# A change to a kernel

A Trainium2 kernel in raw Bass. Each change is traced through the code before it is run; then its result is given, and at the end why.

## The inputs

From the reference program:

~~~python
D_MODEL = 1024
BATCH = 1
SEQ = 256
DEPTH = 2
DEC_BATCH = 8
DEC_SEQ = 16
PAST_LEN = 256
CHUNK = 64
N_HEADS = 16
HEAD_DIM = D_MODEL // N_HEADS
D_FF = 2816
CONV_K = 31
N_A = DEPTH // 2
N_B = DEPTH - N_A
N_SUB = 3
ALPHA = float((2 * DEPTH) ** 0.25)
BETA = float((8 * DEPTH) ** -0.25)
Q_BLOCK = 128
LN_EPS = 1e-5
kernel_name = 'yoco_conformer_fox_stream_step'
_drawn_inputs = setup_inputs
def setup_inputs(seed: int = 0) -> dict:
    key = jax.random.key(seed)
    ks = jax.random.split(key, 40)
    n = lambda i, shape, s: jax.random.normal(ks[i], shape, jnp.float32) * s
    D = D_MODEL
    return {
        'x_prompt': n(0, (BATCH, SEQ, D), 1.0),
        'x_sample': n(1, (DEC_BATCH, DEC_SEQ, D), 1.0),
        'cache_conv': n(2, (N_A, DEC_BATCH, CONV_K - 1, D), 0.5),
        'cache_k': n(3, (DEC_BATCH, PAST_LEN, N_HEADS, HEAD_DIM), 1.0),
        'cache_v': n(4, (DEC_BATCH, PAST_LEN, N_HEADS, HEAD_DIM), BETA),
        'cache_logf': jax.nn.log_sigmoid(3.0 + n(5, (DEC_BATCH, PAST_LEN, N_HEADS), 1.0)),
        'c_prompt': n(6, (BATCH, D), 1.0),
        'c_sample': n(7, (DEC_BATCH, D), 1.0),
        'w_ada': n(8, (DEPTH, D, N_SUB * 3 * D), 0.1 * D ** -0.5),
        'b_ada': n(9, (DEPTH, N_SUB * 3 * D), 0.01),
        'ln_g': 1.0 + n(10, (DEPTH, N_SUB, D), 0.01),
        'ln_b': n(11, (DEPTH, N_SUB, D), 0.01),
        'ffn_w_gate': n(12, (DEPTH, 2, D, D_FF), D ** -0.5),
        'ffn_w_up': n(13, (DEPTH, 2, D, D_FF), D ** -0.5),
        'ffn_w_down': n(14, (DEPTH, 2, D_FF, D), BETA * D_FF ** -0.5),
        'pw1_w': n(15, (N_A, D, 2 * D), D ** -0.5),
        'pw1_b': n(16, (N_A, 2 * D), 0.01),
        'dw_w': n(17, (N_A, CONV_K, D), CONV_K ** -0.5),
        'dw_b': n(18, (N_A, D), 0.01),
        'conv_ln_g': 1.0 + n(19, (N_A, D), 0.01),
        'conv_ln_b': n(20, (N_A, D), 0.01),
        'pw2_w': n(21, (N_A, D, D), BETA * D ** -0.5),
        'pw2_b': n(22, (N_A, D), 0.01),
        'w_ada_kv': n(23, (D, 2 * D), 0.1 * D ** -0.5),
        'b_ada_kv': n(24, (2 * D,), 0.01),
        'w_k': n(25, (D, D), D ** -0.5),
        'w_v': n(26, (D, D), BETA * D ** -0.5),
        'w_f': n(27, (D, N_HEADS), D ** -0.5),
        'b_f': jnp.linspace(1.0, 6.0, N_HEADS, dtype=jnp.float32) + n(28, (N_HEADS,), 0.01),
        'w_q': n(29, (N_B, D, D), D ** -0.5),
        'w_o': n(30, (N_B, D, D), BETA * D ** -0.5),
    }
def setup_inputs(seed=0):
    import zlib
    import numpy as np
    out = dict(_drawn_inputs(seed))
    spreads = {}
    factors = {'cache_logf': 8.0,
     'b_ada': 3.721,
     'pw1_b': 5.351,
     'dw_b': 8.0,
     'conv_ln_g': 8.0,
     'conv_ln_b': 8.0,
     'pw2_b': 7.823,
     'b_ada_kv': 3.964}
    for name, (base, spread) in spreads.items():
        noise = np.random.default_rng([zlib.crc32(name.encode()), seed]).standard_normal(out[name].shape)
        drawn = base * np.exp(spread * noise) if base else spread * noise
        out[name] = __import__('jax').numpy.asarray(drawn.astype(out[name].dtype))
    for name, factor in factors.items():
        out[name] = (out[name] * factor).astype(out[name].dtype)
    return out
~~~

## The kernel

This version passes the check below. Parts that the changes do not touch are left out, as marked.

~~~python
from contextlib import ExitStack
import numpy as np
import concourse.bass as bass
from concourse import mybir
F32 = mybir.dt.float32
F32R = mybir.dt.float32r
ALU = mybir.AluOpType
ACT = mybir.ActivationFunctionType
AX = mybir.AxisListType
P = 128
D = 1024
KT = D // P
SEQ = 256
DB, DS = 8, 16
T = SEQ + DB * DS
FF = 2816
FT = FF // P
PAST = 256
H, HD = 16, 64
CK = 31
HIST = CK - 1
QUADS = CK // 4
REST = CK - 4 * QUADS
UROW = HIST + SEQ + DB * (HIST + DS)
UW = UROW + 2
UR = UROW - 2
NG = 1 + DB
# ... lines 28 to 30 left out
RING = 4
# ... lines 32 to 38 left out
U_PW2 = U_PW1 + 2 * KT
# ... lines 40 to 43 left out
U_Q = U_FFN2 + FFN_UNITS
U_O = U_Q + KT
# ... lines 46 to 48 left out
FIRST_CHUNKS = 8
# ... lines 50 to 67 left out
PARTS = ((0, 1), (1, 1), (2, 2), (4, 2), (6, 2))
# ... lines 69 to 74 left out
JOBS = (("p", 0), ("p", 1), ("s", 0), ("p", 2), ("s", 1), ("p", 3), ("s", 2), ("p", 4), ("s", 3), ("p", 5), ("s", 4),
# ... lines 76 to 82 left out
PLACES = (6 * [RAW4] + [GAP_A, GAP_B, GAP_E] + [RAW4] + [GAP_A, GAP_B, GAP_C] + [GAP_D, GAP_F, GAP_E]
# ... lines 84 to 93 left out
PIECE_USES = _piece_uses()
def build_program(nc, W, ADA0, ADA, par_d, con_d, x_d, c_d, conv_d, cw_d, kt_d, v_d, lf_d, wf_d,
                  y_o, kT_o, v_o, lf_o, conv_o, nc_d):
    with ExitStack() as ctx:
        place = [(nc.sbuf_base + 31) // 32 * 32]
        def at(name, shape, offset, dt=F32):
            return nc.alloc_sbuf_tensor_at(name, shape, dt, offset=offset)
        def sb(name, shape, dt=F32):
            n = int(np.prod(shape[1:])) * 4
            o = place[0]
            place[0] += (n + 31) // 32 * 32
            return at(name, shape, o, dt)
        def sem(name):
            return ctx.enter_context(nc.semaphore(name))
        xa = sb("xa", [P, KT, T])
        z = sb("z", [P, KT, T])
        hH = sb("hH", [P, KT, T], F32R)
        hL = sb("hL", [P, KT, T], F32R)
# ... lines 112 to 115 left out
        hid = place[0]
        hidH = sb("hidH", [P, FT, T], F32R)
        hidL = sb("hidL", [P, FT, T], F32R)
        BLK = KT * T * 4
        land = at("land", [P, FIRST_CHUNKS, 2, 4, 256], hid)
        h32 = at("h32", [P, KT, T], hid + 3 * BLK)
        uF = at("uF", [P, KT, UW], hid)
        taps4 = at("taps4", [P, 2, QUADS + 1, P], hid + 4 * KT * UW)
# ... lines 124 to 132 stand in the diff
        kF = at("kF", [P, KT, T], hid + 3 * BLK)
        vS = at("vS", [P, 3, D], hid + 4 * BLK)
        hH_off = hH.manual_sbuf_range[0]
# ... lines 136 to 143 left out
        lf_e = at("lf_e", [H, T], hL_off + 8 * T)
        lf_g = at("lf_g", [H, T], hL_off + 12 * T)
# ... lines 146 to 155 left out
        assert 65536 + 4 * NK <= 2 * FT * T * 4
        par = sb("par", [P, N_PAR])
        con = sb("con", [P, C_SELH])
# ... lines 159 to 164 stand in the diff
        Bm = sb("Bm", [P, 2, KT, NG])
# ... lines 166 to 171 stand in the diff
        zs = sb("zs", [P, T])
        rstd = sb("rstd", [P, T])
        mS = sb("mS", [P, T])
        vC = sb("vC", [P, 3, NB32])
        cS = sb("cS", [P, T])
        sqb = sb("sqb", [P, 2, T])
# ... lines 178 to 184 stand in the diff
        mT = at("mT", [P, NB32, 32], zs.manual_sbuf_range[0])
        vT = at("vT", [P, NB32, 32], sqb.manual_sbuf_range[0])
# ... lines 187 to 189 left out
        ncXH = at("ncXH", [P, NCX], mS.manual_sbuf_range[0], F32R)
        conS = at("conS", [P, N_CONST - C_SELH], sqb.manual_sbuf_range[0])
# ... lines 192 to 204 stand in the diff
        MEAN, VAR, ADB = bank[6], bank[4], bank[7]
        def pcol(name, c=0, n=1):
            a = PAR[name][0]
            return par[:, bass.ds(a + c, n)]
        par_in, wf_in, con_in, x_in, c_in, convc_in, lf_in, conv_out = (sem(n) for n in (
# ... lines 210 to 213 left out
        w_lo = sem("w_lo")
# ... lines 215 to 218 left out
        cact_ok, init_dve, init_pool = sem("cact_ok"), sem("init_dve"), sem("init_pool")
        z_ready = sem("z_ready")
        c_mm, cs_done, xc_done, xcp_done, y0_done = (sem(n) for n in (
            "c_mm", "cs_done", "xc_done", "xcp_done", "y0_done"))
        sq_done, sqs_done, ys_done, mean_ok, var_ok = (sem(n) for n in (
            "sq_done", "sqs_done", "ys_done", "mean_ok", "var_ok"))
        ms_done, sd_done = sem("ms_done"), sem("sd_done")
        vr_done, rs_done, zc_done, zn_done = (sem(n) for n in (
            "vr_done", "rs_done", "zc_done", "zn_done"))
# ... lines 228 to 234 stand in the diff
        prod = [sem(f"prod{i}") for i in range(4)]
        hidh = [sem(f"hidh{i}") for i in range(4)]
        hidl = [sem(f"hidl{i}") for i in range(4)]
# ... lines 238 to 247 stand in the diff
        q_done, qp_done, qbd_done, nc_zero = (sem(n) for n in ("q_done", "qp_done", "qbd_done", "nc_zero"))
        ka_in, va_in, kn_in = sem("ka_in"), sem("va_in"), sem("kn_in")
        sk_in, sv_in = ([sem(f"{n}{i}") for i in range(2)] for n in ("sk_in", "sv_in"))
        turn_mm, turned = sem("turn_mm"), sem("turned")
        s_mm, nm_done, p_done, ri_done, pn_done, t_mm, pt_done, pv_mm, pv_free = (sem(n) for n in (
            "s_mm", "nm_done", "p_done", "ri_done", "pn_done", "t_mm", "pt_done", "pv_mm", "pv_free"))
        y_done = sem("y_done")
        GATE_VEC = [V_L0 + 2, V_L0 + 5, V_L0 + 8, V_L1 + 2, V_L1 + 5, V_L1 + 8]
        MODS = [(-1, 0, V_L0, False), (0, 1, V_L0 + 3, False), (2, 2, V_L0 + 6, False),
                (3, 3, V_KV, True), (3, 3, V_L1, False), (4, 4, V_L1 + 3, False), (5, 5, V_L1 + 6, False)]
        M_S0, M_S1, M_PW2, M_S2, M_KV, M_S3, M_S4, M_O, M_S5 = range(9)
# ... lines 259 to 264 stand in the diff
        B_CONV, B_CONV_GAP, B_PW2_GAP, B_O_GAP = 9, (10, 11, 12), (13, 14, 15), (34, 35)
        def streams(ap):
# ... lines 267 to 271 left out
        def window(ap, q):
            return (ap[:, q:q + SEQ],
                    ap[:, HIST + SEQ:UROW].rearrange("p (b t) -> p b t", b=DB)[:, :, q:q + DS])
# ... lines 275 to 280 left out
        def eaten(q):
# ... lines 282 to 291 stand in the diff
            def w_unit(n, slot, wait=True):
                if wait:
                    sp.wait_ge(w_lo, n - (RING - 1))
# ... lines 295 to 298 left out
            def piece(s, kq):
                place, before = PLACES[s][kq], PIECE_USES[4 * s + kq][1]
# ... lines 301 to 361 left out
            ffn(0)
# ... lines 363 to 382 stand in the diff
                w_units(U_PW1 + RING + RING * i, RING)
# ... lines 384 to 394 left out
            sp.wait_ge(w_used, U_PW2)
            for s, kq in ((0, 2), (0, 3), (1, 0), (1, 1), (1, 2), (1, 3)):
                piece(B_CONV_GAP[s], kq)
            sp.wait_ge(cv_mm, KT - 1)
            for kq in range(1, 4):
# ... lines 400 to 412 stand in the diff
            sp.wait_ge(a_mm, last_in("H", FFN_GAP[1]))
            sp.dma_start(lfS[:, :, 0:PAST], lf_d).then_inc(lf_in, 16)
            w_units(U_K + RING, 2 * RING)
            sp.wait_ge(ncum_done, NG)
            sp.dma_start(nc_d[2], lfA[:]).then_inc(nc_out, 16)
            sp.dma_start(lf_o, lf_n[:]).then_inc(lfo_done, 16)
# ... lines 419 to 467 left out
            for g in range(4):
# ... lines 469 to 479 stand in the diff
                    pool.wait_ge(xa_done, KT * (n + (n == 0)))
                if q == 0:
                    g.tensor_tensor(z[:, 0, :], z[:, 0, :], cS[:], ALU.subtract).then_inc(y0_done, 1)
                else:
                    ks = slice(2 * q, 2 * q + 2)
                    g.tensor_tensor(xa[:, ks, :], xa[:, ks, :], cS[:].unsqueeze(1).to_broadcast([P, 2, T]),
                                    ALU.subtract).then_inc(xcp_done, 1)
            def add_tile(n, k):
# ... lines 488 to 490 left out
                elif k > 2:
                    pool.wait_ge(ys_done, 5 * n + k - 2)
                    g.tensor_tensor(zs[:], zs[:], z[:, k, :], ALU.add).then_inc(ys_done, 1)
            def add_square(n, k):
                pool.wait_ge(sq_done, KT * n + k + 1)
                if k == 1:
                    g.tensor_tensor(sqs[:], sqb[:, 0], sqb[:, 1], ALU.add).then_inc(sqs_done, 1)
                else:
# ... lines 499 to 505 stand in the diff
                    add_square(n, k)
            def modulate(mi):
                n, _, _, kv = MODS[mi]
                dst = kv32 if mi in (3, 4) else h32
                if mi > 0:
                    pool.wait_ge(ab_done, mi)
                for k0, nk in PARTS:
# ... lines 513 to 520 left out
                    g.tensor_tensor(dd, streams(z[:, ks, SEQ:T]),
                                    over_tokens(Am[:, mi % 2, ks, 1:NG], nk), ALU.mult).then_inc(hs1_done, nk)
                    pool.wait_ge(hs1_done, KT * mi + k0 + nk)
                    g.tensor_tensor(dd, dd, over_tokens(Bm[:, mi % 2, ks, 1:NG], nk), ALU.add)\
# ... lines 525 to 532 stand in the diff
            residual(0)
# ... lines 534 to 536 left out
            g.memset(uF[:, :, 0:HIST], 0.0).then_inc(hist_ok, 1)
            g.memset(uF[:, :, UROW:UW], 0.0).then_inc(hist_ok, 1)
            for k in range(KT):
# ... lines 540 to 555 stand in the diff
            sums(3)
            modulate(3)
            pool.wait_ge(f_mm, 1)
            pool.wait_ge(hl_done, 8 * M_KV + 8)
# ... lines 560 to 564 left out
            def block_q(b):
                for hh in range(2):
                    rows = slice(HD * hh, HD * hh + HD)
                    g.tensor_copy(qbd[rows, b % 2, :, DS * hh:DS * hh + DS],
                                  q32[rows, :, SEQ + DS * b:SEQ + DS * b + DS]).then_inc(qbd_done, 1)
                    pool.wait_ge(qbd_done, 2 * b + hh + 1)
            def pair_q(i):
                for hh in range(2):
                    rows = slice(HD * hh, HD * hh + HD)
                    g.tensor_copy(qP[rows, i % 2, hh, :], q32[rows, i, 0:SEQ]).then_inc(qp_done, 1)
# ... lines 575 to 580 stand in the diff
                if i > 1:
# ... lines 582 to 593 left out
        def _(act):
            a = nc.scalar
            def refill(n, slot, wait_used=True):
                if wait_used:
                    act.wait_ge(w_used, n - (RING - 1))
                act.wait_ge(w_in[slot], landed(n, slot))
                a.activation(wH[:, slot, :], raw[:, slot, :], ACT.Copy).then_inc(w_hi, 1)
            def landed(n, slot):
                return 4 * n - 4 * slot + 16
            def shift(n):
                act.wait_ge(c_mm, n + 1)
                a.activation(cS[:], MEAN[:, 0:T], ACT.Copy, scale=float(KT)).then_inc(cs_done, 1)
            def square(n, k):
                if k == 0:
                    act.wait_ge(y0_done, n + 1)
                else:
                    act.wait_ge(z_ready, 2 + KT * n + k + 1)
                if k >= 2:
                    act.wait_ge(sqs_done, 6 * n + max(1, k - 2))
                a.activation(sqb[:, k % 2], z[:, k, :], ACT.Square).then_inc(sq_done, 1)
# ... lines 614 to 680 left out
            split_h(M_S1, 1, h32, hH)
# ... lines 682 to 688 stand in the diff
                a.activation(sg[:, j, :], bank[2 * j + 1][:, 0:T], ACT.Sigmoid,
                             bias=pcol("pw1_b", KT + d)).then_inc(sig_done, 1)
# ... lines 691 to 702 stand in the diff
            a.preload_act_table(ACT.Sqrt)
            mean_square(1, ACT.Silu)
            act.wait_ge(a_mm, last_in("H", B_CONV_GAP))
            for k0, nk in PARTS:
                act.wait_ge(zn_done, KT * 1 + k0 + nk)
                for k in range(k0, k0 + nk):
                    a.activation(h32[:, k, :], z[:, k, :], ACT.Silu, bias=pcol("cln_b", k),
                                 scale=pcol("cln_g", k)).then_inc(silu_done, 1)
                act.wait_ge(silu_done, k0 + nk)
# ... lines 712 to 736 stand in the diff
                    a.activation(kF[:, RING * i + j, :], bank[j][:, 0:T], ACT.Copy).then_inc(kf_done, 1)
                    refill(n + RING, j)
# ... lines 739 to 806 left out
        def _(dve):
            v = nc.vector
            small = [0]
            def step(op):
                small[0] += 1
                op.then_inc(sm_done, 1)
                dve.wait_ge(sm_done, small[0])
            def refill(n, slot):
                dve.wait_ge(w_hi, n + 1)
                v.tensor_tensor(wL[:, slot, :], raw[:, slot, :], wH[:, slot, :].bitcast(F32), ALU.subtract)\
                    .then_inc(w_lo, 1)
# ... lines 818 to 835 left out
            def center(n, k0, nk):
                dve.wait_ge(cs_done, n + 1)
                v.tensor_tensor(xa[:, k0:k0 + nk, :], xa[:, k0:k0 + nk, :],
                                cS[:].unsqueeze(1).to_broadcast([P, nk, T]), ALU.subtract).then_inc(xc_done, 1)
# ... lines 840 to 888 left out
            def prepare_first(pair):
                first_modulation(2 * pair)
                first_modulation(2 * pair + 1)
                dve.wait_ge(a0_mod, 2 * pair + 2)
                ks = slice(2 * pair, 2 * pair + 2)
                shift, scale = mods[:, 2 * pair:2 * pair + 2, :], mods[:, KT + 2 * pair:KT + 2 * pair + 2, :]
                gg = pcol("ln_g", 2 * pair, 2).unsqueeze(2).to_broadcast([P, 2, NG])
                bb = pcol("ln_b", 2 * pair, 2).unsqueeze(2).to_broadcast([P, 2, NG])
                step(v.scalar_tensor_tensor(Am[:, 0, ks], scale, 1.0, gg, ALU.add, ALU.mult))
                step(v.scalar_tensor_tensor(Bm[:, 0, ks], scale, 1.0, bb, ALU.add, ALU.mult))
                v.tensor_tensor(Bm[:, 0, ks], Bm[:, 0, ks], shift, ALU.add).then_inc(ab0_done, 1)
            def prepare(mi):
                _, e, vec, _ = MODS[mi]
                dve.wait_ge(a_mod, 1 + 2 * (vec + 2) - FIRST_CHUNKS // 2)
                shift, scale = mods[:, KT * vec:KT * vec + KT, :], mods[:, KT * vec + KT:KT * vec + 2 * KT, :]
                gg = pcol("ln_g", e * KT, KT).unsqueeze(2).to_broadcast([P, KT, NG])
                bb = pcol("ln_b", e * KT, KT).unsqueeze(2).to_broadcast([P, KT, NG])
                step(v.scalar_tensor_tensor(Am[:, mi % 2], scale, 1.0, gg, ALU.add, ALU.mult))
                step(v.scalar_tensor_tensor(Bm[:, mi % 2], scale, 1.0, bb, ALU.add, ALU.mult))
                v.tensor_tensor(Bm[:, mi % 2], Bm[:, mi % 2], shift, ALU.add).then_inc(ab_done, 1)
# ... lines 909 to 913 left out
            def rest(m, src, hi, lo, k0, nk):
                ks = slice(k0, k0 + nk)
                dve.wait_ge(hh_done, KT * m + k0 + nk)
                v.tensor_tensor(lo[:, ks, :], src[:, ks, :], hi[:, ks, :].bitcast(F32), ALU.subtract)\
                    .then_inc(hl_done, nk)
# ... lines 919 to 921 left out
            def gate(r):
                vec = GATE_VEC[r]
                dve.wait_ge(a_mod, 1 + 2 * (vec + 1) - FIRST_CHUNKS // 2)
                v.tensor_scalar(Gm[:, r % 2], mods[:, KT * vec:KT * vec + KT, :], 1.0,
                                1.0 if r in (1, 4) else 0.5, ALU.add, ALU.mult).then_inc(gm_done, 1)
# ... lines 927 to 952 stand in the diff
                r, n_ln = FFN_SUB[fi], FFN_LN[fi]
# ... lines 954 to 995 left out
            PREP = {0: [1], 1: [2], 2: [3, 4], 3: [5], 4: [6], 5: []}
# ... lines 997 to 1002 left out
            dve.sem_inc(u_done, 2)
            for fi in range(4):
                dve.sem_inc(prod[fi], 2)
            dve.wait_ge(par_in, 16)
            v.memset(eps[:], EPS)
# ... lines 1008 to 1022 stand in the diff
                acc = (total[:, 0:SEQ], total[:, SEQ:T].rearrange("p (b t) -> p b t", b=DB))
                shift = (cS[:, 0:SEQ], cS[:, SEQ:T].rearrange("p (b t) -> p b t", b=DB))
# ... lines 1025 to 1028 left out
                for q in range(REST):
                    w = pcol("dw_rest", KT * q + d)
                    for part in range(2):
                        src = window(uF[:, d], 4 * QUADS + q)[part]
# ... lines 1033 to 1040 left out
            def conv_out_tile(d):
                rest_taps(d)
                dve.wait_ge(cv_mm, d + 1)
                dve.wait_ge(xa_done, KT + d + 1)
                dve.wait_ge(rest_done, 2 * REST * (d + 1))
                v.scalar_tensor_tensor(z[:, d, :], bank[4 + d % 2][:, 0:T], pcol("dw_b", d), (rstd, mS)[d % 2][:],
                                       ALU.add, ALU.add).then_inc(z_ready, 1)
            for d in range(KT):
# ... lines 1049 to 1053 left out
                v.scalar_tensor_tensor(uS, A[:, SEQ:T].rearrange("p (b t) -> p b t", b=DB),
                                       pcol("pw1_b", d), sg[:, j, SEQ:T].rearrange("p (b t) -> p b t", b=DB),
# ... lines 1056 to 1081 stand in the diff
            for n in range(U_K + RING, U_K + 2 * RING):
                refill(n, n % RING)
            dve.wait_ge(f_mm, 1)
            step(v.tensor_scalar(lf_l[:], bank[6][0:H, 0:T], par[0:H, PAR["b_f"][0]:PAR["b_f"][0] + 1], None,
# ... lines 1086 to 1092 stand in the diff
            dve.wait_ge(lf_in, 16)
            step(v.tensor_copy(lfS[:, :, PAST:NK], lf_n[:, SEQ:T].rearrange("h (b t) -> h b t", b=DB)))
# ... lines 1095 to 1170 left out
        def _(pe):
            mm = nc.tensor.matmul
            def tile_w(ring, slot, k):
                return ring[:, slot, k * P:(k + 1) * P]
            def unit(n, slot, out, movH, movL, k0=0, nk=8, start=True, stop=True, ready=None):
                pe.wait_ge(w_lo, n + 1)
                for k in range(nk):
                    if ready is not None and k % 2 == 0:
                        pe.wait_ge(hl_done, KT * ready + k + 2)
                    for q, (w, m) in enumerate(((wH, movH), (wH, movL), (wL, movH))):
# ... lines 1181 to 1205 stand in the diff
                for j in range(4):
                    op = mm(out[32 * j:32 * j + 32, 0:cols], cact[:, k, :], tile[:, cols * j:cols * j + cols],
# ... lines 1208 to 1232 left out
            def shift(n):
                if n == 0:
                    pe.wait_ge(con_in, 32)
                pe.wait_ge(z_ready, 2 + KT * n + 1)
                mm(MEAN[:, 0:T], ones, z[:, 0, :], start=True, stop=True).then_inc(c_mm, 1)
# ... lines 1238 to 1248 left out
            def ffn(fi):
                u, (s, n_up, n_down) = FFN_U[fi], FFN_ADA[fi]
                m = FFN_M[fi]
                def gate_up(i, block=None, half=0):
                    for j in range(2):
                        f, n = 2 * i + j, u + 4 * i + 2 * j
                        pe.wait_ge(prod[fi], f + 1)
                        unit(n, 2 * j, bank[2 * j][:, 0:T], hH, hL)
                        unit(n + 1, 2 * j + 1, bank[2 * j + 1][:, 0:T], hH, hL)
# ... lines 1258 to 1265 stand in the diff
                        gate_up(2 * i + 2, s + i, 1)
                if n_up < 5:
# ... lines 1268 to 1283 left out
            def first_pair(pair):
                for p in (2 * pair, 2 * pair + 1):
                    c = FIRST[p]
                    if p > 1:
                        pe.wait_ge(a0_tv, p - 1)
                    pe.wait_ge(land_in[c], 32)
                    for k in range(KT):
                        op = four_blocks((ADB, MEAN)[p % 2], 64, land[:, c, k // 4, k % 4], k, k == 0, k == KT - 1)
                    op.then_inc(a0_mm, 1)
# ... lines 1293 to 1309 stand in the diff
                op.then_inc(cv_mm, 1)
            for d in range(KT):
                j, n = d % 2, U_PW1 + 2 * d
                if d == 0:
                    lead(U_PW1, hH, hL, M_S1)
# ... lines 1315 to 1342 stand in the diff
            pe.wait_ge(a_tv, FFN_GAP[1][2] + 2)
            for k in range(KT):
                op = mm(bank[6][0:H, 0:T], wf[:, k, :], kv32[:, k, :], start=k == 0, stop=k == KT - 1)
            op.then_inc(f_mm, 1)
# ... lines 1347 to 1458 left out
            for n in range(NJ + 3):
# ... lines 1460 to 1466 left out
                    transposes(n - 1)
# ... lines 1468 to 1474 stand in the diff
    return w.reshape(k, P, n, P).transpose(2, 1, 0, 3)
def _cols(a):
    return np.ascontiguousarray(a.reshape(-1, P).T)
def _weight_stream(i):
# ... lines 1479 to 1484 left out
        for q, (k0, nk) in enumerate(DOWN_K):
            W[u + 2 * FT + q:u + FFN_UNITS:3, :, 0:nk * P] = down[:, :, k0:k0 + nk].reshape(KT, P, nk * P)
    def square(u, w):
        W[u:u + KT] = _tiles(w).reshape(KT, P, UNIT)
# ... lines 1489 to 1501 left out
    taps = np.zeros((4 * QUADS, D), np.float32)
# ... lines 1503 to 1539 left out
    n0 = 256 * FIRST_CHUNKS
# ... lines 1541 to 1574 left out
~~~

## The check

Each version is built for the chip and then run in the instruction-level simulator with its race detector on. The run must end, and the outputs must be finite and agree with the reference within bounds. A version can fail by a data race, a semaphore race, a deadlock, NaN or inf, wrong values, a read of memory that it has not written, or a refusal by the build. The simulator fills memory that was never written with NaN and refuses most reads of bytes that still belong to an earlier tile.

## Change 1, to the kernel above

~~~diff
--- before.py
+++ after.py
@@ -124,9 +124,10 @@
         o4 = hid + 4 * KT * UW + 8 * (QUADS + 1) * P
         conv_in = at("conv_in", [P, KT, DB, HIST], o4)
         u4 = at("u4", [P, 3, 4, UW], o4)
-        conv_st = at("conv_st", [P, KT, HIST * NG], o4 + 32 * UW)
-        assert o4 + 4 * KT * DB * HIST <= hid + 3 * BLK and KT * HIST * NG <= 16 * UW
-        assert o4 + 48 * UW <= hid + 2 * FT * T * 4
+        u4_tail = at("u4_tail", [P, 2, UW], o4 + 48 * UW)
+        conv_st = at("conv_st", [P, KT - 1, HIST * NG], o4)
+        assert o4 + 4 * KT * DB * HIST <= hid + 3 * BLK and o4 + 4 * (KT - 1) * HIST * NG <= hid + 3 * BLK
+        assert o4 + 56 * UW <= hid + 2 * FT * T * 4
         kvH = at("kvH", [P, KT, T], hid, F32R)
         kvL = at("kvL", [P, KT, T], hid + BLK, F32R)
         kv32 = at("kv32", [P, KT, T], hid + 2 * BLK)
@@ -159,6 +160,10 @@
         conR = sb("conR", [P, N_ROUND], F32R)
         mods = sb("mods", [P, KT * N_VEC, NG])
         craw = sb("craw", [P, KT, 32])
+        qbd = sb("qbd", [P, 2, KT, 2 * DS])
+        u4_own = sb("u4_own", [P, UW])
+        u4_low = at("u4_low", [P, UW], craw.manual_sbuf_range[0])
+        assert craw.manual_sbuf_range[0] + 4 * UW <= u4_own.manual_sbuf_range[0]
         cact = sb("cact", [P, KT, 32])
         wf = sb("wf", [P, KT, H])
         Am = sb("Am", [P, 2, KT, NG])
@@ -166,6 +171,7 @@
         Gm = sb("Gm", [P, 2, KT, NG])
         gA = sb("gA", [P, 7 * KT])
         bA = sb("bA", [P, 7 * KT])
+        bP = sb("bP", [P, KT])
         sg = sb("sg", [P, 2, T])
         tmp = sb("tmp", [P, 2, T])
         epS = sb("epS", [P, 2, DB * DS])
@@ -178,7 +184,6 @@
         sqs = sb("sqs", [P, T])
         eps = sb("eps", [P, 1])
         adaT = sb("adaT", [P, 4, 32])
-        qbd = sb("qbd", [P, 2, KT, 2 * DS])
         nmx = sb("nmx", [P, 4, 2])
         rsm = sb("rsm", [P, 4, 2])
         rin = sb("rin", [P, 4, 2])
@@ -192,13 +197,14 @@
         assert zs.manual_sbuf_range[0] + 4 * (NCS + 2 * SEQ) <= eps.manual_sbuf_range[0]
         om = at("om", [P, 2, P], epS.manual_sbuf_range[0])
         sg_off = sg.manual_sbuf_range[0]
+        conv_end = at("conv_end", [P, HIST * NG], sg_off)
         prS = [at("prS0", [P, NK], sg_off), at("prS1", [P, 512], sg_off + 4 * NK), at("prS2", [P, NK], hid + 65536),
                at("prS3", [P, 512], sg_off + 4 * NK + 2048)]
         assert sg_off + 4 * NK + 4096 <= epS.manual_sbuf_range[0]
         assert place[0] <= nc.sbuf_usable_end, place[0] - nc.sbuf_usable_end
         gap_c = [at(f"gapC{i}", [P, 2, 512], offset) for i, offset in enumerate(
-            (o4 + 48 * UW, hid + 4 * KT * UW, o4, sg.manual_sbuf_range[0]))]
-        assert o4 + 48 * UW + 4096 <= hid + 2 * FT * T * 4 and o4 + 4096 <= hid + 3 * BLK
+            (tmp.manual_sbuf_range[0], hid + 4 * KT * UW, o4 + 32 * UW, o4 + 32 * UW + 4096))]
+        assert tmp.manual_sbuf_range[0] + 4096 <= zs.manual_sbuf_range[0]
         ident = con[:, C_ID:C_ID + P]
         ones = con[:, C_ONES:C_ONES + P]
         bank = [ctx.enter_context(nc.psum_tensor(f"bank{i}", [P, 512], F32)) for i in range(8)]
@@ -228,7 +234,7 @@
         mt_done, vt_done, m2_done, rc_done = (sem(n) for n in ("mt_done", "vt_done", "m2_done", "rc_done"))
         ab0_done, ab_done, hp_done, hs1_done, hs_done, hh_done, hl_done, xa_done = (sem(n) for n in (
             "ab0_done", "ab_done", "hp_done", "hs1_done", "hs_done", "hh_done", "hl_done", "xa_done"))
-        sm_done = sem("sm_done")
+        sm_done, bp_done = sem("sm_done"), sem("bp_done")
         gm_done = sem("gm_done")
         ep1_done = sem("ep1_done")
         sg_done = [sem(f"sg_done{i}") for i in range(4)]
@@ -238,10 +244,10 @@
         hist_ok, sig_done, u_done, cv_mm, convst_ok = (sem(n) for n in (
             "hist_ok", "sig_done", "u_done", "cv_mm", "convst_ok"))
         taps_in = [sem(f"taps_in{i}") for i in range(2)]
-        u4_in = [sem(f"u4_in{i}") for i in range(3)]
+        u4_in = [sem(f"u4_in{i}") for i in range(4)]
         silu_done, rest_done = sem("silu_done"), sem("rest_done")
-        kf_done, vs_done, f_mm, lf_chain, lfe_done, lfg_done, ncum_done, lfo_done = (sem(n) for n in (
-            "kf_done", "vs_done", "f_mm", "lf_chain", "lfe_done", "lfg_done", "ncum_done", "lfo_done"))
+        kf_done, vs_done, f_mm, lf_chain, ncum_done, lfo_done = (sem(n) for n in (
+            "kf_done", "vs_done", "f_mm", "lf_chain", "ncum_done", "lfo_done"))
         kv_out, nc_out, fin_out = sem("kv_out"), sem("nc_out"), sem("fin_out")
         nch_done, ncl_done, conr_done, ncp_in, ncs_in, ncr_done, ncx_in, ncx_out = (sem(n) for n in (
             "nch_done", "ncl_done", "conr_done", "ncp_in", "ncs_in", "ncr_done", "ncx_in", "ncx_out"))
@@ -259,6 +265,7 @@
         FFN_M = [M_S0, M_S2, M_S3, M_S5]
         FFN_U = [U_FFN0, U_FFN1, U_FFN2, U_FFN3]
         FFN_LN = [0, 3, 4, 6]
+        CENTERED, CENTERED_POOL = (0, 2, 6, 8, 10, 14), (0, 2, 2, 4, 6, 6)
         FFN_SUB = [0, 2, 3, 5]
         FFN_ADA = [(0, 5, 1), (16, 5, 1), (25, 5, 1), (36, 0, 0)]
         FFN_GAP = [(6, 7, 8), (22, 23, 24), (31, 32, 33), ()]
@@ -282,10 +289,17 @@
             return 2 + q + 1
         def last_in(places, s):
             return eaten(max(4 * b + kq for b in s for kq in range(4) if PLACES[b][kq][0] in places))
+        def shifted_tile(d, g):
+            if d % 4 < 3:
+                return u4[:, d % 4, g]
+            return (u4_own[:], u4_tail[:, 0], u4_tail[:, 1], u4_low[:])[g]
         def shifted_rows(queue, d, t):
             for g in range(4):
-                queue.dma_start(u4[32 * t:32 * t + 32, d % 3, g, 0:UR], uF[32 * g:32 * g + 32, d, t:t + UR])\
-                    .then_inc(u4_in[d % 3], 16)
+                queue.dma_start(shifted_tile(d, g)[32 * t:32 * t + 32, 0:UR], uF[32 * g:32 * g + 32, d, t:t + UR])\
+                    .then_inc(u4_in[d % 4], 16)
+        def load_taps(queue, d):
+            queue.dma_start(taps4[:, d % 2, 0:QUADS], cw_d[d].rearrange("p (q c) -> p q c", q=QUADS))\
+                .then_inc(taps_in[d % 2], 16)
         block = ctx.enter_context(nc.Block())
         @block.sync
         def _(sp):
@@ -363,20 +377,17 @@
             sp.dma_start(wf[:], wf_d).then_inc(wf_in, 16)
             sp.wait_ge(mean_ok, 1)
             sp.dma_start(conv_in[:], conv_d).then_inc(convc_in, 16)
-            def load_taps(d):
-                sp.dma_start(taps4[:, d % 2, 0:QUADS], cw_d[d].rearrange("p (q c) -> p q c", q=QUADS))\
-                    .then_inc(taps_in[d % 2], 16)
             def conv_tile(d):
                 sp.wait_ge(u_done, 2 + d + 1)
-                if d > 2:
-                    sp.wait_ge(cv_mm, d - 2)
+                if d > 3:
+                    sp.wait_ge(cv_mm, d - 3)
                 for t in range(2):
                     shifted_rows(sp, d, t)
-                if d > 1:
+                if 1 < d < KT - 1:
                     sp.wait_ge(cv_mm, d - 1)
-                    load_taps(d)
-            load_taps(0)
-            load_taps(1)
+                    load_taps(sp, d)
+            load_taps(sp, 0)
+            load_taps(sp, 1)
             piece(B_CONV, 0)
             piece(B_CONV, 1)
             for i in range(4):
@@ -400,13 +411,14 @@
                 piece(B_CONV_GAP[2], kq)
             w_units(U_PW2 + RING, RING)
             sp.wait_ge(convst_ok, 1)
-            sp.dma_start(conv_o, conv_st[:]).then_inc(conv_out, 16)
+            sp.dma_start(conv_o[:, 0:KT - 1], conv_st[:]).then_inc(conv_out, 16)
+            sp.dma_start(conv_o[:, KT - 1], conv_end[:]).then_inc(conv_out, 16)
             sp.wait_ge(a_mm, last_in("C", B_CONV_GAP))
             for kq in range(4):
                 piece(B_PW2_GAP[0], kq)
             for kq in range(4):
                 piece(B_PW2_GAP[1], kq)
-            sp.wait_ge(conv_out, 16)
+            sp.wait_ge(conv_out, 32)
             for kq in range(4):
                 piece(B_PW2_GAP[2], kq)
             ffn(1)
@@ -469,11 +481,10 @@
                 sp.wait_ge(y_done, g + 1)
                 sp.dma_start(y_o[:, 2 * g:2 * g + 2], z[:, 2 * g:2 * g + 2]).then_inc(fin_out, 16)
             sp.wait_ge(fin_out, 64)
-            sp.wait_ge(conv_out, 16)
+            sp.wait_ge(conv_out, 32)
         @block.gpsimd
         def _(pool):
             g = nc.gpsimd
-            g.memset(qbd[:], 0.0).then_inc(init_pool, 1)
             def center(n, q):
                 pool.wait_ge(cs_done, n + 1)
                 if q == 2:
@@ -499,7 +510,7 @@
                     pool.wait_ge(sqs_done, 6 * n + k - 1)
                     g.tensor_tensor(sqs[:], sqs[:], sqb[:, k % 2], ALU.add).then_inc(sqs_done, 1)
             def sums(n):
-                for q in (0, 2, 3):
+                for q in ((0,) if n in (2, 5) else (0, 2, 3)):
                     center(n, q)
                 for k in range(1, KT - 1):
                     add_tile(n, k)
@@ -525,8 +536,12 @@
                         .then_inc(hs_done, nk)
             def residual(e):
                 for k in range(KT):
-                    c = e * KT + k
-                    g.tensor_scalar(xa[:, k, :], z[:, k, :], gA[:, c:c + 1], bA[:, c:c + 1],
+                    c, first = e * KT + k, 0
+                    if e == 1:
+                        first = SEQ
+                        g.tensor_scalar(xa[:, k, 0:SEQ], z[:, k, 0:SEQ], gA[:, c:c + 1], bP[:, k:k + 1],
+                                        ALU.mult, ALU.add)
+                    g.tensor_scalar(xa[:, k, first:T], z[:, k, first:T], gA[:, c:c + 1], bA[:, c:c + 1],
                                     ALU.mult, ALU.add).then_inc(xa_done, 1)
             modulate(0)
             pool.wait_ge(init_dve, 1)
@@ -540,16 +555,22 @@
                 op = g.tensor_copy(uF[:, k, HIST + SEQ:UROW].rearrange("p (b t) -> p b t", b=DB)[:, :, 0:HIST],
                                    conv_in[:, k])
             op.then_inc(hist_ok, 1)
+            pool.wait_ge(bp_done, 1)
             residual(1)
             center(1, 0)
             for k in range(1, KT - 1):
                 add_tile(1, k)
                 add_square(1, k)
-            for k in range(KT):
-                g.tensor_copy(conv_st[:, k, 0:HIST], uF[:, k, SEQ:SEQ + HIST])
-                op = g.tensor_copy(conv_st[:, k, HIST:].rearrange("p (b t) -> p b t", b=DB),
-                                   uF[:, k, HIST + SEQ:UROW].rearrange("p (b t) -> p b t", b=DB)[:, :, DS:DS + HIST])
-            op.then_inc(convst_ok, 1)
+                if k == 4:
+                    pool.wait_ge(u_done, 2 + KT)
+                    pool.wait_ge(cv_mm, k + 1)
+                    for d in range(KT):
+                        to = conv_st[:, d] if d < KT - 1 else conv_end[:]
+                        g.tensor_copy(to[:, 0:HIST], uF[:, d, SEQ:SEQ + HIST])
+                        op = g.tensor_copy(
+                            to[:, HIST:].rearrange("p (b t) -> p b t", b=DB),
+                            uF[:, d, HIST + SEQ:UROW].rearrange("p (b t) -> p b t", b=DB)[:, :, DS:DS + HIST])
+                    op.then_inc(convst_ok, 1)
             sums(2)
             modulate(2)
             residual(2)
@@ -575,6 +596,7 @@
                     pool.wait_ge(qp_done, 2 * i + hh + 1)
             pool.wait_ge(hl_done, 8 * M_S4 + 8)
             g.memset(qP[:], 0.0).then_inc(init_pool, 1)
+            g.memset(qbd[:], 0.0).then_inc(init_pool, 1)
             pool.wait_ge(init_pool, 2)
             pool.wait_ge(xa_done, 5 * KT)
             for kind, i in JOBS:
@@ -682,7 +704,7 @@
             act.wait_ge(hl_done, 8 * M_S1 + 8)
             for d in range(KT):
                 j, n = d % 2, U_PW1 + 2 * d
-                if d == 3:
+                if d == 4:
                     shift(1)
                 act.wait_ge(w_used, n + 2)
                 act.wait_ge(u_done, d + 1)
@@ -691,12 +713,15 @@
                 refill(n + RING, 2 * j)
                 refill(n + RING + 1, 2 * j + 1)
                 act.wait_ge(u_done, 2 + d + 1)
-                if d > 2:
-                    act.wait_ge(cv_mm, d - 2)
+                if d > 3:
+                    act.wait_ge(cv_mm, d - 3)
                 for t in range(2, 4):
                     shifted_rows(act, d, t)
-                if d > 2:
-                    square(1, d - 3)
+                if d > 3:
+                    square(1, d - 4)
+            square(1, KT - 4)
+            act.wait_ge(cv_mm, KT - 2)
+            load_taps(act, KT - 1)
             square(1, KT - 3)
             square(1, KT - 2)
             square(1, KT - 1)
@@ -712,25 +737,26 @@
                 a.activation(hH[:, k0:k0 + nk, :], h32[:, k0:k0 + nk, :], ACT.Copy).then_inc(hh_done, nk)
             def projected(u, n_ln):
                 for d in range(KT):
+                    if d > 1:
+                        square(n_ln, d - 1)
                     refill(u + RING + d, d % RING)
-                    if d == 0:
+                    if d == 1:
                         shift(n_ln)
-                    else:
-                        square(n_ln, d - 1)
+                        square(n_ln, 0)
                 a.preload_act_table(ACT.Sqrt)
                 square(n_ln, KT - 1)
                 mean_square(n_ln, ACT.Silu)
             projected(U_PW2, 2)
             split_h(M_S2, 2, h32, hH)
-            act.wait_ge(conv_out, 16)
+            act.wait_ge(conv_out, 32)
             ffn(1)
             split_h(M_KV, 3, kv32, kvH)
             for i in range(2):
                 if i == 1:
                     act.wait_ge(lf_chain, 1)
-                    a.activation(lf_e[:], lf_e[:], ACT.Exp, scale=-1.0).then_inc(lfe_done, 1)
-                    act.wait_ge(lfe_done, 1)
-                    a.activation(lf_g[:], lf_e[:], ACT.Ln, bias=1.0).then_inc(lfg_done, 1)
+                    a.activation(lf_e[:], lf_e[:], ACT.Exp, scale=-1.0).then_inc(lf_chain, 1)
+                    act.wait_ge(lf_chain, 2)
+                    a.activation(lf_g[:], lf_e[:], ACT.Ln, bias=1.0).then_inc(lf_chain, 1)
                 for j in range(RING):
                     n = U_K + RING * i + j
                     act.wait_ge(w_used, n + 1)
@@ -927,26 +953,23 @@
                 dve.wait_ge(gm_done, r + 1)
             def add_residual(r, d, src, par2, bias=None):
                 G = Gm[:, r % 2]
-                if d in (1, 2, 3):
-                    dve.wait_ge(xc_done, 2 * r + 1 + d // 2)
-                elif d >= 4:
-                    dve.wait_ge(xcp_done, 2 * r + d // 2 - 1)
+                if d >= 4 and r not in (1, 4):
+                    dve.wait_ge(xcp_done, CENTERED_POOL[r] + d // 2 - 1)
+                elif d >= 1:
+                    dve.wait_ge(xc_done, CENTERED[r] + 1 + d // 2)
+                v.scalar_tensor_tensor(z[:, d, 0:SEQ], src[:, 0:SEQ], G[:, d, 0:1], xa[:, d, 0:SEQ],
+                                       ALU.mult, ALU.add)
                 if bias is None:
-                    v.scalar_tensor_tensor(z[:, d, 0:SEQ], src[:, 0:SEQ], G[:, d, 0:1], xa[:, d, 0:SEQ],
-                                           ALU.mult, ALU.add)
                     v.tensor_tensor(epS[:, par2].rearrange("p (b t) -> p b t", b=DB),
                                     src[:, SEQ:T].rearrange("p (b t) -> p b t", b=DB),
                                     G[:, d, 1:NG].unsqueeze(2).to_broadcast([P, DB, DS]), ALU.mult)\
                         .then_inc(ep1_done, 1)
                 else:
-                    v.tensor_scalar(z[:, d, 0:SEQ], src[:, 0:SEQ], bias, G[:, d, 0:1], ALU.add, ALU.mult)
                     v.scalar_tensor_tensor(epS[:, par2].rearrange("p (b t) -> p b t", b=DB),
                                            src[:, SEQ:T].rearrange("p (b t) -> p b t", b=DB), bias,
                                            G[:, d, 1:NG].unsqueeze(2).to_broadcast([P, DB, DS]),
                                            ALU.add, ALU.mult).then_inc(ep1_done, 1)
                 dve.wait_ge(ep1_done, KT * r + d + 1)
-                if bias is not None:
-                    v.tensor_tensor(z[:, d, 0:SEQ], z[:, d, 0:SEQ], xa[:, d, 0:SEQ], ALU.add)
                 v.tensor_tensor(z[:, d, SEQ:T], epS[:, par2], xa[:, d, SEQ:T], ALU.add).then_inc(z_ready, 1)
             def ffn(fi):
                 u, (s, n_up, n_down) = FFN_U[fi], FFN_ADA[fi]
@@ -1008,15 +1031,21 @@
             g0, b0 = PAR["ln_g"][0], PAR["ln_b"][0]
             v.tensor_scalar(gA[:], par[:, g0:g0 + 7 * KT], ALPHA, None, ALU.mult)
             v.tensor_scalar(bA[:], par[:, b0:b0 + 7 * KT], ALPHA, None, ALU.mult).then_inc(init_dve, 1)
-            for pair in range(KT // 2):
-                prepare_first(pair)
-                for k0, nk in PARTS:
-                    if k0 // 2 == pair:
-                        rest(M_S0, h32, hH, hL, k0, nk)
-                if pair == 0:
-                    for n in range(RING):
-                        refill(n, n)
+            prepare_first(0)
+            rest(M_S0, h32, hH, hL, 0, 1)
+            rest(M_S0, h32, hH, hL, 1, 1)
+            for n in range(RING):
+                refill(n, n)
+            prepare_first(1)
+            rest(M_S0, h32, hH, hL, 2, 2)
+            prepare_first(2)
+            prepare_first(3)
+            rest(M_S0, h32, hH, hL, 4, 2)
+            rest(M_S0, h32, hH, hL, 6, 2)
             ffn(0)
+            gate(1)
+            step(v.tensor_tensor(bP[:], pcol("pw2_b", 0, KT), Gm[:, 1, :, 0], ALU.mult))
+            v.tensor_tensor(bP[:], bP[:], bA[:, KT:2 * KT], ALU.add).then_inc(bp_done, 1)
             dve.wait_ge(hist_ok, 3)
             def rest_taps(d):
                 total = (rstd, mS)[d % 2]
@@ -1056,26 +1085,27 @@
                                        ALU.add, ALU.mult).then_inc(u_done, 1)
                 refill(n + RING, 2 * j)
                 refill(n + RING + 1, 2 * j + 1)
-                if d > 1:
-                    conv_out_tile(d - 2)
+                if d > 2:
+                    conv_out_tile(d - 3)
+            conv_out_tile(KT - 3)
             conv_out_tile(KT - 2)
             modulation(B_CONV)
             conv_out_tile(KT - 1)
             normalise(1, (M_PW2, h32, hH, hL), B_CONV_GAP, bank[3])
             def projected(u, r, n_ln, with_bias, gap):
-                gate(r)
+                if r > 1:
+                    gate(r)
+                for mi in PREP[r]:
+                    prepare(mi)
                 dve.wait_ge(xa_done, KT * (r + 1))
                 for d in range(KT):
                     if d == 1:
                         center(n_ln, 1, 1)
-                    if d == KT - 1:
-                        for mi in PREP[r]:
-                            prepare(mi)
                     dve.wait_ge(w_used, u + d + 1)
                     add_residual(r, d, bank[d % RING], d % 2, bias=pcol("pw2_b", d) if with_bias else None)
                     refill(u + RING + d, d % RING)
-                    if d == 1:
-                        center(n_ln, 2, 2)
+                    if d in (1, 3, 5):
+                        center(n_ln, d + 1, 2)
                 normalise(n_ln, NEXT_H[r], gap)
             projected(U_PW2, 1, 2, True, B_PW2_GAP)
             ffn(1)
@@ -1086,7 +1116,7 @@
                                  ALU.add))
             step(v.tensor_scalar(lf_m[:], lf_l[:], 0.0, None, ALU.min))
             v.scalar_tensor_tensor(lf_e[:], lf_m[:], -2.0, lf_l[:], ALU.mult, ALU.add).then_inc(lf_chain, 1)
-            dve.wait_ge(lfg_done, 1)
+            dve.wait_ge(lf_chain, 3)
             step(v.tensor_tensor(lf_n[:], lf_m[:], lf_g[:], ALU.subtract))
             for n in range(U_V, U_V + RING):
                 refill(n, n % RING)
@@ -1181,25 +1211,31 @@
                         op = mm(out, tile_w(w, slot, k), m[:, k0 + k, :],
                                 start=start and k == 0 and q == 0, stop=stop and k == nk - 1 and q == 2)
                 op.then_inc(w_used, 1)
-            def lead(n0, movH, movL, ready, before={}):
+            def lead(n0, movH, movL, ready, before={}, units=RING, together=1):
                 def three(j, k):
                     for q, (w, m) in enumerate(((wH, movH), (wH, movL), (wL, movH))):
                         op = mm(bank[j][:, 0:T], tile_w(w, j, k), m[:, k, :],
                                 start=k == 0 and q == 0, stop=k == KT - 1 and q == 2)
                     return op
-                for k in range(KT - 2):
+                if together > 1:
+                    pe.wait_ge(hl_done, KT * ready + together)
+                    for j in range(units):
+                        pe.wait_ge(w_lo, n0 + j + 1)
+                        for k in range(together):
+                            three(j, k)
+                for k in range(together if together > 1 else 0, KT - 2):
                     if k in before:
                         before[k]()
                     if k < 2:
                         pe.wait_ge(hl_done, KT * ready + k + 1)
                     elif k % 2 == 0:
                         pe.wait_ge(hl_done, KT * ready + k + 2)
-                    for j in range(RING):
+                    for j in range(units):
                         if k == 0:
                             pe.wait_ge(w_lo, n0 + j + 1)
                         three(j, k)
                 pe.wait_ge(hl_done, KT * ready + KT)
-                for j in range(RING):
+                for j in range(units):
                     three(j, KT - 2)
                     three(j, KT - 1).then_inc(w_used, 1)
             def four_blocks(out, cols, tile, k, start, stop):
@@ -1258,8 +1294,10 @@
                     if block is not None:
                         for j in range(2):
                             loop_piece(block, s, 2 * half + j)
-                lead(u, hH, hL, m, {0: lambda: first_pair(0), 2: middle_pairs,
-                                    4: lambda: first_pair(3)} if fi == 0 else {})
+                if fi == 0:
+                    lead(u, hH, hL, m, {2: middle_pairs, 3: lambda: first_pair(3)}, together=2)
+                else:
+                    lead(u, hH, hL, m)
                 if n_up:
                     with pe.Fori(0, n_up) as i:
                         gate_up(2 * i + 1, s + i, 0)
@@ -1293,17 +1331,23 @@
             def middle_pairs():
                 first_pair(1)
                 first_pair(2)
+            def keep_clock(n):
+                for _ in range(n):
+                    mm(bank[3][:, 0:256], cact[:, 0:4, :].rearrange("p k c -> p (k c)"),
+                       cact[:].rearrange("p k c -> p (k c)"), start=True, stop=True)
+            first_pair(0)
+            keep_clock(12)
             ffn(0)
             def taps(d):
                 s, out = d % 2, bank[4 + d % 2]
                 pe.wait_ge(taps_in[s], 16 * (d // 2) + 16)
-                pe.wait_ge(u4_in[d % 3], 256 * (d // 3) + 256)
+                pe.wait_ge(u4_in[d % 4], 256 * (d // 4) + 256)
                 pe.wait_ge(z_ready, 2 + KT + d - 1)
                 for part in range(2):
                     for q in range(QUADS):
                         for g in range(4):
                             rows = slice(32 * g, 32 * g + 32)
-                            src = window(u4[:, d % 3, g], 4 * q)[part]
+                            src = window(shifted_tile(d, g), 4 * q)[part]
                             acc = out[rows, 0:SEQ] if part == 0 else \
                                 out[rows, SEQ:T].rearrange("p (b t) -> p b t", b=DB)
                             op = mm(acc, taps4[:, s, q, rows], src, start=q == 0, stop=q == QUADS - 1)
@@ -1315,28 +1359,30 @@
                 elif d > 1:
                     pe.wait_ge(u_done, d + 1)
                     unit(n, 2 * j, bank[2 * j][:, 0:T], hH, hL)
-                    if d == 3:
+                    if d == 4:
                         shift(1)
                     unit(n + 1, 2 * j + 1, bank[2 * j + 1][:, 0:T], hH, hL)
                 if d in (4, 6):
                     body_piece(B_CONV, d - 4)
                     body_piece(B_CONV, d - 3)
-                if d > 1:
-                    taps(d - 2)
+                if d > 2:
+                    taps(d - 3)
+            taps(KT - 3)
             taps(KT - 2)
             taps(KT - 1)
             pe.wait_ge(u_done, 2 + KT)
             stats(1, B_CONV_GAP, bank[3])
             pe.wait_ge(u_done, 2 + KT)
-            def projected(u, n_ln, m, gap):
-                for d in range(KT):
+            def projected(u, n_ln, m, gap, together):
+                lead(u, hH, hL, m, units=together)
+                for d in range(together, KT):
+                    if d == max(2, together):
+                        shift(n_ln)
                     if d >= RING:
                         pe.wait_ge(z_ready, 2 + KT * n_ln + d - RING + 1)
-                    unit(u + d, d % RING, bank[d % RING][:, 0:T], hH, hL, ready=m if d == 0 else None)
-                    if d == 1:
-                        shift(n_ln)
+                    unit(u + d, d % RING, bank[d % RING][:, 0:T], hH, hL)
                 stats(n_ln, gap)
-            projected(U_PW2, 2, M_PW2, B_PW2_GAP)
+            projected(U_PW2, 2, M_PW2, B_PW2_GAP, 3)
             ffn(1)
             lead(U_K, kvH, kvL, M_KV)
             pe.wait_ge(wf_in, 16)
@@ -1468,7 +1514,7 @@
                 if n == 0:
                     query(RING + 2)
                     query(RING + 3)
-            projected(U_O, 5, M_O, B_O_GAP)
+            projected(U_O, 5, M_O, B_O_GAP, 2)
             ffn(3)
 def _tiles(w):
     k, n = w.shape[0] // P, w.shape[1] // P
~~~

### Trace

**Step 1. Hunks in order.**
- Layout: `u4_tail` added at o4+48·UW, `conv_st` (7 tiles) moved to o4, `qbd` moved beside `craw`, `u4_own` and `u4_low` (over craw and qbd) added, `bP` added, `conv_end` placed on `sg`, `gap_c` moved.
- Semaphores: `bp_done` and a fourth `u4_in` added; `lfe_done` and `lfg_done` folded into `lf_chain`.
- `CENTERED` tables; `shifted_tile` gives four rotating convolution tiles; `load_taps` takes a queue.
- SP: `cv_mm` waits one tile later, tap 7 leaves for ACT, two conv_out DMAs and waits of 32.
- Pool: qbd memset late, sums(2) and sums(5) centre z[0] only, residual(1) adds bP, the conv_st copies go into k==4.
- ACT: shift and squares one trip later, projected reordered, lf chain.
- DVE: one fused prompt residual, unrolled start, early gate(1) and bP, conv_out_tile(d-3), prepare moved, centres at d=1,3,5.
- PE: `lead` gains units/together, first_pair(0) and keep_clock lead, taps(d-3), projected starts with lead.

**Step 2. Addresses.** UW=656, BLK=12288, hid holds 67584 bytes, and o4=hid+20992+8192=hid+29184. u4 ends at 29184+31488=60672 and u4_tail at 65920, so it fits. conv_st takes 7·270·4=7560 and ends at 36744, below h32 at 36864. u4_low needs 2624 of craw 1024 + qbd 2048. tmp+epS is 3072+1024=4096, exactly gap_c[0]. SBUF grows by about 2656 bytes; the total cannot be formed, since N_PAR and other sizes are left out.

**Step 3. Can conv_st overwrite live u4?** It lies in slot 0 (29184..39680), used by tiles 0 and 4. Pool waits `cv_mm, k + 1` = 5, which follows taps(4), and no tile 8 exists. conv_end on sg waits `u_done, 2 + KT`, after DVE's last sg read. Before ffn(1), ACT waits conv_out 32, the full count of both DMAs.

**Step 4. Fourth tile.** Tiles 3 and 7 use it. Each tile adds 4·4·16=256, and taps(7) waits 256·1+256=512. Tile 7's rows start after cv_mm≥4, so tile 3 was read. u4_low covers craw, consumed when cact was made, and qbd, whose memset now follows hl_done M_S4. The highest sample column read is 286+322+40=648, below the 652 written. No unwritten column is reached.

**Step 5. Taps.** Slot 1 receives 1, 3 and 5 from SP and 7 from ACT after `cv_mm, KT - 2` = 6, meaning taps(5) had already seen taps_in[1]≥48. Two queues share the semaphore, yet never with both loads in flight.

**Step 6. Does the extra lag deadlock?** Trip 3: PE runs taps(0), DVE conv_out_tile(0) gives z_ready 11. Trip 4: PE shift(1) wants 11, ACT shift(1) wants c_mm 2; PE needs only weights refilled at trip 2. Middle: SP conv_tile(5) waits cv_mm 4, from taps(3) at PE trip 6, whose weights come from w_units at i=2 (d=6,7). The conv_tile calls are in left-out lines; the printed w_units heads each loop body. End: taps(5) wants tile 3's z, taps(6) tile 4's, taps(7) tile 5's (z_ready 16). DVE supplies tile 4 on trip 7, then 5. ACT square(4) precedes its cv_mm 6 wait and needs tile 4 and sqs_done 8, from Pool's add_square(1, 2). The chain advances.

**Step 7. Pool's inserted block.** After add_square(1,4), sqs_done is 6+4=10. ACT square 6 waits for 10, and square 7 for 11, which comes after the copies. The copies need cv_mm 5 and u_done 10, neither of which depends on square 7.

**Step 8. Gap pieces.** C pieces 1..3 load at cv_mm≥7. gap_c[1] is taps slot 0, last used by tile 6; gap_c[2] and [3] lie at 50176..58368, inside u4 slot 2, also last used by tile 6 and above h32's end at 49152. gap_c[0] needs tmp and epS idle; DVE writes epS again after w_used of U_PW2, and PE eats these pieces earlier in its order. The address tables of GAP_D, GAP_E and GAP_F are left out, so an overlap with the new conv_st cannot be judged.

**Step 9. Bias.** (src+b)·G+xa becomes src·G+(xa+b·G). bP = pw2_b·Gm[:,1,:,0]+bA[8:16], used for prompt columns; samples keep the explicit bias and bA. gate(1) wants a_mod 1+12−4=9; blocks 0..8 are finished by ffn(0). The step wait orders the two bP operations. Pool waits bp_done, and DVE posts it before waiting hist_ok. The first half of each residual carries no increment; GPSIMD cores are each strict FIFO per the Trainium skill's TensorE page, so the second half's completion on all eight covers it.

**Step 10. Centring counts.** xc per sublayer is 2,4,2,2,4, giving bases 0,2,6,8,10,14; xcp is 2,0,2,2,0, giving 0,2,2,4,6,6. Both match the tables. For r=1, d=1 waits base+1, d=4 base+3 and d=6 base+4; the centres at d=1,3,5 precede each.

**Step 11. projected.** PE lead(3) gives w_used u+3; DVE d=0 gives z_ready 19; PE shifts at d=3; ACT at d=1 refills, shifts, then squares 0 after Pool's y0. ACT square(1) precedes the d=2 refill, while DVE add_residual(1) needs only centring and w_used u+2. No cycle. prepare(2) wants a_mod 13, and blocks 0..12 give 14; prepare(6) wants 35, and blocks 0..33 give 35, assuming the initial count that the `1 +` implies. In the O projection bank 1 is now written after hl_done 1 rather than 8; the attention bank map is left out, so this stays open.

**Step 12. Start of PE.** first_pair(0) satisfies prepare_first(0). lead(together=2) wants hl_done 2 and w_lo, both issued before prepare_first(1). Pairs 1 and 2 run at k=2 and pair 3 at k=3, before hl_done 6 is awaited, which matches DVE order. keep_clock writes bank 3 with stationary [128,128] and moving [128,256]; the lead restarts that bank with start=True. Its cact operands are those first_pair reads; the cact_ok wait itself is unprinted.

**Step 13. lf_chain.** DVE makes 1, ACT Exp 2 after waiting 1, Ln 3 after waiting 2, and DVE waits 3. Each value has one possible source among the printed lines.

**Step 14. Weighing.** No printed line gives a certain fault. The riskiest new access is conv_st over u4 slot 0, closed by `pool.wait_ge(cv_mm, k + 1)`. The remaining risk is a data race through hidden gap places or O-projection banks. The forecast is a pass.

Verdict before the run: it passes the check (chance of passing: 73 in 100).

### Result

The version passed the check.

## Why change 1 passed

A near version failed with a data race:

~~~text
RaceCondition: Single-core race (core 0)
WRITE(h32_60) without proper synchronization with prior op READ(conv_st_66) that updates None to 16, but this WRITE only waited on None >= 0. The prior op is SDMA packets on HWDGE queue of SP (qSPDynamicHW) engines 0,1,2,3,4,5,6,7,8,9,10,11,12,13,14,15 (#238 on engine 0).
Prior Instruction I-516 :  SP DMACopy wait:S[convst_ok]>=1 out=[dt.float32@conv_o_set:[[2160, 128], [1, 2160]]] in=[dt.float32@conv_st_66_set:[[2160, 128], [1, 2160]]] queue=qSPDynamicHW mode=Copy oob_is_err=True cce_op=AluOpType.bypass single_packet=False ant_dge_precooked=True  update:S[conv_out]+=16
[cut]
~~~

From that version to this one (the hunks that bear on the fault; 4 others are left out):

~~~diff
--- before.py
+++ after.py
@@ -126,6 +126,6 @@
         u4 = at("u4", [P, 3, 4, UW], o4)
         u4_tail = at("u4_tail", [P, 2, UW], o4 + 48 * UW)
-        conv_st = at("conv_st", [P, KT, HIST * NG], o4)
-        assert o4 + 4 * KT * DB * HIST <= hid + 3 * BLK and KT * HIST * NG <= 16 * UW
+        conv_st = at("conv_st", [P, KT - 1, HIST * NG], o4)
+        assert o4 + 4 * KT * DB * HIST <= hid + 3 * BLK and o4 + 4 * (KT - 1) * HIST * NG <= hid + 3 * BLK
         assert o4 + 56 * UW <= hid + 2 * FT * T * 4
         kvH = at("kvH", [P, KT, T], hid, F32R)
@@ -198,4 +198,5 @@
         om = at("om", [P, 2, P], epS.manual_sbuf_range[0])
         sg_off = sg.manual_sbuf_range[0]
+        conv_end = at("conv_end", [P, HIST * NG], sg_off)
         prS = [at("prS0", [P, NK], sg_off), at("prS1", [P, 512], sg_off + 4 * NK), at("prS2", [P, NK], hid + 65536),
                at("prS3", [P, 512], sg_off + 4 * NK + 2048)]
@@ -411,5 +412,6 @@
             w_units(U_PW2 + RING, RING)
             sp.wait_ge(convst_ok, 1)
-            sp.dma_start(conv_o, conv_st[:]).then_inc(conv_out, 16)
+            sp.dma_start(conv_o[:, 0:KT - 1], conv_st[:]).then_inc(conv_out, 16)
+            sp.dma_start(conv_o[:, KT - 1], conv_end[:]).then_inc(conv_out, 16)
             sp.wait_ge(a_mm, last_in("C", B_CONV_GAP))
             for kq in range(4):
@@ -564,7 +566,8 @@
                     pool.wait_ge(cv_mm, k + 1)
                     for d in range(KT):
-                        g.tensor_copy(conv_st[:, d, 0:HIST], uF[:, d, SEQ:SEQ + HIST])
+                        to = conv_st[:, d] if d < KT - 1 else conv_end[:]
+                        g.tensor_copy(to[:, 0:HIST], uF[:, d, SEQ:SEQ + HIST])
                         op = g.tensor_copy(
-                            conv_st[:, d, HIST:].rearrange("p (b t) -> p b t", b=DB),
+                            to[:, HIST:].rearrange("p (b t) -> p b t", b=DB),
                             uF[:, d, HIST + SEQ:UROW].rearrange("p (b t) -> p b t", b=DB)[:, :, DS:DS + HIST])
                     op.then_inc(convst_ok, 1)
~~~

`conv_st` could most easily have broken against `h32`. With UW = 656, `o4` is hid+29184, and `h32` starts at hid+3·12288 = hid+36864.

The near version kept `[P, KT, HIST * NG]` at `o4`: 8·270·4 = 8640 bytes, ending at hid+37824, so 960 bytes lay inside `h32`. Its assert, `KT * HIST * NG <= 16 * UW`, bounded only the size. I-516 reads all 2160 floats per partition after `convst_ok`. The message says the `h32` write lacks synchronization with that read. The likely writer is ACT's Silu into `h32`; the message does not print it. Those writes wait on `a_mm` and `zn_done`, and ACT's `conv_out` wait comes only before `ffn(1)`.

Here `[P, KT - 1, HIST * NG]` takes 7560 bytes and ends at hid+36744, 120 bytes below `h32`. The new assert `o4 + 4 * (KT - 1) * HIST * NG <= hid + 3 * BLK` states this. Tile 7 goes to `conv_end` on `sg`, held until `act.wait_ge(conv_out, 32)`, the full count of both DMAs. The kernel before the change was protected by `o4 + 32 * UW` = hid+50176, above `h32`'s end at hid+49152.

The rule, from the message: an engine's write over bytes a DMA reads must be ordered after its completion. For an engine's write against a DMA's read, as here, disjoint bytes need no such order.

On a chip. No chip run of this version is shown, and a pass in the simulator leaves that open.

The trace in hindsight. The forecast was right. Step 2 decided it: "ends at 36744, below h32 at 36864". Step 3 covered the other half, `conv_end` on `sg` and the full count of 32.

Step 4 is false in "The highest sample column read is 286+322+40=648": the highest is 286+322+24+15 = 647, still below 652.

Step 14 ranks `conv_st` over u4 slot 0 first; the near run shows that its extent against `h32` was the tighter place, with 120 bytes to spare.

The pass settles for the checker the doubts on hidden gap places (step 8), O-projection banks (step 11) and `cact_ok` (step 12). The unprinted `conv_tile` calls (step 6), hidden vector offsets (step 9) and the initial `a_mod` count (step 11) rested on left-out lines.

To carry over. When a staging buffer that a DMA reads is moved in hand-placed SBUF, add its end address in bytes against the next live buffer, and where they overlap look for a wait on the DMA's full completion count before that buffer's next write; an assert on size alone does not show this.
